# A change to a kernel

A Trainium2 kernel in raw Bass for eight cores. Each change is traced through the code before it is run; then its result is given, and at the end why.

## The reference

~~~python
import math
import jax, jax.numpy as jnp
from jax import lax
import numpy as np
D_MODEL = 1024
BATCH = 1
SEQ = 16384
DEPTH = 1
DEC_BATCH = 2
DEC_SEQ = 8192
PAST_LEN = 128
N_GROUPS = 3
WINDOWS = (128, 512, 2048)
DILATIONS = (1, 4, 16)
HEADS_PER_GROUP = 8
HEAD_DIM = 64
ATTN_WIDTH = HEADS_PER_GROUP * HEAD_DIM
QKV_WIDTH = N_GROUPS * ATTN_WIDTH
CONV_WIDTH = 512
CONV_K = 3
N_BRANCH = 2
IN_WIDTH = 3 * QKV_WIDTH + ATTN_WIDTH + 4 * CONV_WIDTH + N_BRANCH * D_MODEL
RMS_EPS = 1e-6
NEG_BIG = -1e30
kernel_name = "hybrid_dilated_attn_shortconv_encoder"
def _alibi_slopes():
    n = N_GROUPS * HEADS_PER_GROUP
    s = 2.0 ** (-8.0 * np.arange(1, n + 1) / n)
    return jnp.asarray(s.astype(np.float32).reshape(N_GROUPS, HEADS_PER_GROUP))
def _split_points():
    sizes = [QKV_WIDTH, QKV_WIDTH, QKV_WIDTH, ATTN_WIDTH,
             CONV_WIDTH, CONV_WIDTH, CONV_WIDTH, CONV_WIDTH, N_BRANCH * D_MODEL]
    return [int(v) for v in np.cumsum(sizes)[:-1]]
def _rmsnorm(x, g):
    xf = x.astype(jnp.float32)
    y = xf * lax.rsqrt(jnp.mean(xf * xf, axis=-1, keepdims=True) + RMS_EPS) * g.astype(jnp.float32)
    return y.astype(x.dtype)
def _dilated_band_attention(q, k, v, dil, radius, slopes):
    B, S, H, Dh = q.shape
    L = S // dil
    blk = radius
    nb = -(-L // blk)
    Lp = nb * blk
    def to_res(t):
        return t.reshape(B, L, dil, H, Dh).transpose(0, 2, 1, 3, 4)
    qr, kr, vr = to_res(q), to_res(k), to_res(v)
    qb = jnp.pad(qr, ((0, 0), (0, 0), (0, Lp - L), (0, 0), (0, 0))).reshape(B, dil, nb, blk, H, Dh)
    def key_windows(t):
        tp = jnp.pad(t, ((0, 0), (0, 0), (blk, blk + Lp - L), (0, 0), (0, 0)))
        tb = tp.reshape(B, dil, nb + 2, blk, H, Dh)
        return jnp.concatenate([tb[:, :, :-2], tb[:, :, 1:-1], tb[:, :, 2:]], axis=3)
    kw, vw = key_windows(kr), key_windows(vr)
    s = jnp.einsum('brnqhd,brnkhd->brhnqk', qb, kw,
                   preferred_element_type=jnp.float32) * (1.0 / math.sqrt(Dh))
    n_idx = jnp.arange(nb)[:, None, None]
    qpos = n_idx * blk + jnp.arange(blk)[None, :, None]
    kpos = (n_idx - 1) * blk + jnp.arange(3 * blk)[None, None, :]
    rel = jnp.abs(kpos - qpos)
    valid = (rel <= radius) & (kpos >= 0) & (kpos < L)
    dist = (rel * dil).astype(jnp.float32)
    bias = -slopes[:, None, None, None] * dist[None]
    s = jnp.where(valid, s + bias, NEG_BIG)
    m = jnp.max(s, axis=-1, keepdims=True)
    p = jnp.exp(s - m)
    den = jnp.sum(p, axis=-1)
    o = jnp.einsum('brhnqk,brnkhd->brnqhd', p, vw.astype(jnp.float32))
    o = o / jnp.transpose(den, (0, 1, 3, 4, 2))[..., None]
    lse = (m[..., 0] + jnp.log(den)).transpose(0, 1, 3, 4, 2)
    o = o.reshape(B, dil, Lp, H, Dh)[:, :, :L].transpose(0, 2, 1, 3, 4).reshape(B, S, H, Dh)
    lse = lse.reshape(B, dil, Lp, H)[:, :, :L].transpose(0, 2, 1, 3).reshape(B, S, H)
    return o, lse
def _layer(x, norm_g, w_in, b_gate, conv_w, w_attn_out, w_conv_out, w_o):
    B, S, _ = x.shape
    hn = _rmsnorm(x, norm_g)
    proj = jnp.einsum('bsd,de->bse', hn, w_in)
    q, k, v, z_a, hc, gb, gc, z_b, g = jnp.split(proj, _split_points(), axis=-1)
    shp = (B, S, N_GROUPS, HEADS_PER_GROUP, HEAD_DIM)
    q, k, v = q.reshape(shp), k.reshape(shp), v.reshape(shp)
    slopes = _alibi_slopes()
    outs, lses = [], []
    for gi in range(N_GROUPS):
        dil = DILATIONS[gi]
        radius = WINDOWS[gi] // (2 * dil)
        o, l = _dilated_band_attention(q[:, :, gi], k[:, :, gi], v[:, :, gi], dil, radius, slopes[gi])
        outs.append(o)
        lses.append(l)
    wts = jax.nn.softmax(jnp.stack(lses), axis=0)
    attn = jnp.einsum('gbsh,gbshd->bshd', wts, jnp.stack(outs))
    attn = attn.reshape(B, S, ATTN_WIDTH).astype(x.dtype)
    a = jnp.einsum('bsc,cd->bsd', jax.nn.silu(z_a) * attn, w_attn_out)
    u = gc * hc
    up = jnp.pad(u, ((0, 0), (1, 1), (0, 0)))
    conv = conv_w[0] * up[:, :-2] + conv_w[1] * up[:, 1:-1] + conv_w[2] * up[:, 2:]
    c = jnp.einsum('bsc,cd->bsd', jax.nn.silu(z_b) * (gb * conv), w_conv_out)
    gates = jax.nn.sigmoid(g + b_gate)
    g_a, g_c = jnp.split(gates, N_BRANCH, axis=-1)
    merged = g_a * a + g_c * c
    return x + jnp.einsum('bsd,de->bse', merged, w_o)
def setup_inputs(seed: int = 0) -> dict:
    key = jax.random.key(seed)
    ks = jax.random.split(key, 10)
    f32 = jnp.float32
    x_prompt = jax.random.normal(ks[0], (BATCH, SEQ, D_MODEL), f32)
    x_sample = jax.random.normal(ks[1], (DEC_BATCH, DEC_SEQ, D_MODEL), f32)
    norm_g = 1.0 + 0.02 * jax.random.normal(ks[2], (DEPTH, D_MODEL), f32)
    w_in = jax.random.normal(ks[3], (DEPTH, D_MODEL, IN_WIDTH), f32) * D_MODEL ** -0.5
    b_gate = 0.01 * jax.random.normal(ks[4], (DEPTH, N_BRANCH * D_MODEL), f32)
    conv_w = jax.random.normal(ks[5], (DEPTH, CONV_K, CONV_WIDTH), f32) * CONV_K ** -0.5
    w_attn_out = jax.random.normal(ks[6], (DEPTH, ATTN_WIDTH, D_MODEL), f32) * ATTN_WIDTH ** -0.5
    w_conv_out = jax.random.normal(ks[7], (DEPTH, CONV_WIDTH, D_MODEL), f32) * CONV_WIDTH ** -0.5
    w_o = jax.random.normal(ks[8], (DEPTH, D_MODEL, D_MODEL), f32) * D_MODEL ** -0.5
    final_g = 1.0 + 0.02 * jax.random.normal(ks[9], (D_MODEL,), f32)
    return {"x_prompt": x_prompt, "x_sample": x_sample, "norm_g": norm_g, "w_in": w_in,
            "b_gate": b_gate, "conv_w": conv_w, "w_attn_out": w_attn_out,
            "w_conv_out": w_conv_out, "w_o": w_o, "final_g": final_g}
def reference(x_prompt, x_sample, norm_g, w_in, b_gate, conv_w, w_attn_out, w_conv_out, w_o, final_g):
    hp, hs = x_prompt, x_sample
    for l in range(DEPTH):
        hp = _layer(hp, norm_g[l], w_in[l], b_gate[l], conv_w[l], w_attn_out[l], w_conv_out[l], w_o[l])
        hs = _layer(hs, norm_g[l], w_in[l], b_gate[l], conv_w[l], w_attn_out[l], w_conv_out[l], w_o[l])
    y_prompt = _rmsnorm(hp, final_g)
    y_sample = _rmsnorm(hs, final_g)
    return (y_prompt, y_sample)
~~~

## The kernel

This version passes the check below. Parts that the changes do not touch are left out, as marked.

~~~python
import contextlib
import numpy as np
import ml_dtypes
import concourse.bass as bass
import concourse.mybir as mybir
from concourse.bass_utils import run_bass_kernel_spmd
F32 = mybir.dt.float32
BF16 = mybir.dt.bfloat16
AF = mybir.ActivationFunctionType
ALU = mybir.AluOpType
NCORES = 8
D = 1024
INW = 9216
TOK_CORE = 4096
NOWN = 2048
XROWS = 6144
OWN0 = 1024
EPS = 1e-6
DIL = (1, 4, 16)
KTN = (17, 20, 32)
KOV = (1, 4, 16)
VB_T = 192
NT = XROWS // 128
WT = XROWS
X_BYTES = 84224
C_Q, C_K, C_V, C_ZA, C_HC, C_GB, C_GC, C_ZB, C_G = 0, 1536, 3072, 4608, 5120, 5632, 6144, 6656, 7168
CF_HB, CF_CW, CF_FL, CF_BG, CF_MH = 0, 16, 28, 32, 48
# ... lines 28 to 35 left out
    for t, base in enumerate((-64, 64)):
# ... lines 37 to 49 left out
class View:
    def __init__(self, ap2d):
        self.t = ap2d.tensor
        self.off = ap2d.offset
        self.ps = ap2d.ap[0][0]
        self.base = ap2d
    def ap(self, col, dims, p0=0, npart=128):
        return bass.AP(self.t, self.off + p0 * self.ps + col, [[self.ps, npart]] + [list(d) for d in dims])
    def cols(self, c0, n, p0=0, npart=128):
        return self.ap(c0, [[1, n]], p0, npart)
class Signal:
    def __init__(self, name, step=1):
        self.name, self.step = name, step
        self.total, self.sent, self.at = 0, 0, {}
        self.h = None
    def plan(self, key):
        self.total += self.step
        self.at[key] = self.total
    def done(self, ins, key):
        self.sent += self.step
        assert self.at[key] == self.sent, (self.name, key)
        ins.then_inc(self.h, self.step)
class Lane:
# ... lines 73 to 75 left out
    def wait_ge(self, sig, value):
        if value <= self.met.get(sig.name, 0):
            return
        self.met[sig.name] = value
        if self.held is not None:
            self.e.wait_ge(*self.held)
        self.held = (sig.h, value)
    def do(self, ins):
        if self.held is not None:
            ins._wait_ge(*self.held)
            self.held = None
        return ins
    def start(self):
        if self.held is not None:
            self.e.wait_ge(*self.held)
            self.held = None
        return self.e
    def keep(self, ins):
        self.do(ins).then_inc(self.own.h, 1)
        self.n += 1
    def wait_kept(self):
# ... lines 97 to 103 stand in the diff
        for _g in (2, 1, 0):
            for _c in (C_Q, C_K, C_V):
                WBLOCKS.append(_c + _g * 512 + _hp * 128)
        WBLOCKS.append(C_ZA + _hp * 128)
for _dt in range(4):
    WBLOCKS.append(C_G + _dt * 128)
    WBLOCKS.append(C_G + 1024 + _dt * 128)
def block_of(u, what):
# ... lines 112 to 155 stand in the diff
    nload = KOV[g] if h else 0
    out = [("ustart", u)] + [("q", u, c) for c in range(4)]
    if g == 0:
        out += [("k", u, 128 * h + 512 * c, 512) for c in range(4)]
        if not h:
            out.append(("k", u, 2048, 128))
    else:
        out += [("k", u, 512 * c, 512) for c in range(nload // 4, KTN[g] // 4)]
    out += [("v", u, t0, min(4, KTN[g] - t0)) for t0 in range(nload, KTN[g], 4)]
    if not h:
        out.append(("save", u))
# ... lines 167 to 197 left out
        done = 0
# ... lines 199 to 217 left out
        late.append(lambda values=values: values(7))
# ... lines 219 to 222 left out
def stage_c():
    out = [("cw2",), ("chunk", 1), ("x3", 0), ("x3", 1)]
    mm = [0]
    def tick(b0):
        i = mm[0]
        out.append(("out", i, b0))
        mm[0] += 1
        if i:
            out.append(("fin", i - 1))
        if i + 2 < 32:
            out.append(("x3", i + 2))
    for c in range(8):
# ... lines 235 to 238 left out
        if c + 2 < 8:
            out.append(("chunk", c + 2))
    for k in range(4):
        tick((6, 0, 2, 4)[k])
# ... lines 243 to 255 stand in the diff
        self.ov = S("s_values")
        self.gt = S("s_gateproj")
# ... lines 258 to 264 stand in the diff
        self.qk = S("s_qk")
        self.ex = S("s_exp")
        self.oa = S("s_acc_act")
        self.dn = S("s_den")
        self.th = S("s_tanh_za")
        self.tg = S("s_tanh_gate")
# ... lines 271 to 277 stand in the diff
        self.gcs = S("s_gcs")
        self.one = S("s_ones")
        self.vb = S("s_v")
        self.mk = S("s_masked")
# ... lines 282 to 286 left out
        self.xs = S("s_resid")
        self.yn = S("s_y")
        self.rstd = S("s_rstd")
# ... lines 290 to 296 stand in the diff
        self.d_gst = many("d_gst", 2)
        self.d_la, self.d_lc = many("d_la", 2), many("d_lc", 2)
        self.d_wao, self.d_wco, self.d_gx, self.d_wo = S("d_wao", 16), S("d_wco", 16), many("d_gx", 8), many("d_wo", 8)
        self.d_x3, self.d_y = many("d_x3", 4), many("d_y", 4)
# ... lines 301 to 317 stand in the diff
                (self.d_w[n] if n < 8 else self.d_cw[n - 8]).plan(("cw", n))
            elif kind == "stat":
                self.sq.plan(a[0])
# ... lines 321 to 337 stand in the diff
            elif kind == "conv2":
# ... lines 339 to 349 stand in the diff
                self.step_of[ct, c] = k
            elif kind == "store":
                self.d_gcs[a[0] % 2].plan(a[0])
            elif kind == "w":
                self.d_w[a[0] % 8].plan(a[0])
# ... lines 355 to 423 left out
        self.fin_no = {key: n for n, key in enumerate(self.gst.at)}
        self.av_no = {key: n for n, key in enumerate(self.ov.at)}
        self.av_keys = list(self.ov.at)
# ... lines 427 to 437 stand in the diff
        if use[0] == "v":
            return self.vb, self.vb.at[use]
        if use[0] == "za":
            return self.thz, self.thz.at[use[1:]]
        return self.qk, self.qk.at[use]
    def merge_read(self, use):
        sig = self.tg if use[0] == "gate" else self.sg
        return sig, sig.at[use[1:]]
def build_program():
    nc = bass.Bass("TRN2", target_bir_lowering=False)
    xw = nc.dram_tensor("xw", [XROWS, D], F32, kind="ExternalInput")
    w_in = nc.dram_tensor("w_in", [INW, D], F32, kind="ExternalInput")
    w_ao = nc.dram_tensor("w_ao", [512, D], F32, kind="ExternalInput")
    w_co = nc.dram_tensor("w_co", [512, D], F32, kind="ExternalInput")
    w_o = nc.dram_tensor("w_o", [D, D], F32, kind="ExternalInput")
# ... lines 453 to 456 left out
    et_d = nc.dram_tensor("etab", [24 * 128, 256], BF16, kind="ExternalInput")
# ... lines 458 to 462 left out
    S = Signals()
    with contextlib.ExitStack() as es:
        def sb(name, shape, dt):
            return es.enter_context(nc.sbuf_tensor(name, shape, dt))
        hnT_t = sb("hnT", [128, 8 * WT], BF16)
# ... lines 468 to 470 left out
        cf_t = sb("cf", [128, 64], F32)
        stat_t = sb("stat", [128, 32], F32)
# ... lines 473 to 477 left out
        hnT, wbf, etv, cf, stat = View(hnT_t[:]), View(wbf_t[:]), View(et_t[:]), View(cf_t[:]), View(stat_t[:])
        patc, patt, ident = View(cbf_t[:, 0:128]), View(patt_t[:]), View(cbf_t[:, 128:256])
        def xb(boff, nbytes, dt):
            a = X_t[:, boff // 2:(boff + nbytes) // 2]
            return View(a.bitcast(F32) if dt == F32 else a)
        def bank(b, nb=1):
# ... lines 484 to 490 stand in the diff
        hcs_ = [xb(58368 + 2048 * i, 2048, F32) for i in range(2)]
        sz_ = [xb(62464 + 2048 * i, 2048, F32) for i in range(2)]
        ca = xb(66560, 2064, F32)
        gcs_ = [xb(68736 + 1040 * i, 1040, BF16) for i in range(2)]
        gb = xb(70912, 4096, F32)
        xn_ = [xb(75008 + 2048 * i, 2048, BF16) for i in range(4)]
        junk = xb(81920, 2048, BF16)
        qt_ = [xb(24576 * i, 4096, BF16) for i in range(2)]
        kt_ = [xb(24576 * i + 4096, 8192, BF16) for i in range(2)]
        vb_ = [xb(24576 * i + 12288, 12288, BF16) for i in range(2)]
        vb32_ = [xb(24576 * i + 12288, 12288, F32) for i in range(2)]
        acc = xb(49152, 16384, F32)
        pr_ = [xb(65536 + 2048 * i, 2048, BF16) for i in range(3)]
        rsc_ = [xb(71680 + 2048 * i, 2048, F32) for i in range(2)]
        th_ = [xb(75776 + 2048 * i, 2048, F32) for i in range(2)]
        gst_ = [xb(79872 + 1024 * i, 1024, BF16) for i in range(2)]
        wao, wco = xb(0, 8192, BF16), xb(8192, 8192, BF16)
        GA_ = [xb(16384, 4096, BF16), xb(40960, 4096, BF16)]
        GC_ = [xb(20480, 4096, BF16), xb(45056, 4096, BF16)]
# ... lines 510 to 517 left out
        def conv_cols(k):
            sc, ct, c = CONV[k]
            a0 = 1 if c == 0 else 0
            return ct, c, a0, (513 - a0 if c == 7 else 512 - a0)
# ... lines 522 to 527 left out
        def k_start(g, h):
            return OWN0 + NOWN * h - 64 * DIL[g]
# ... lines 530 to 532 left out
            if g == 1:
                return dst.ap(128 * c, [[512, 4], [1, 128]]) if per else dst.ap(512 * c, [[128, 4], [1, 128]]), [[1, 4], [4, 128]]
            return dst.ap(2048 * (c // 4) + 32 * (c % 4), [[128, 16], [1, 32]]), [[1, 16], [16, 32]]
# ... lines 536 to 544 stand in the diff
        def sync_program(e):
            sp = Lane(e)
            for st in STAGE_A + STAGE_B + STAGE_C:
# ... lines 548 to 560 stand in the diff
                    ct, c, a0, n = conv_cols(k)
                    sp.wait_ge(S.gcs, S.gcs.at[k])
                    S.d_gcs[k % 2].done(sp.start().dma_start(
                        out=bass.AP(gc_d, ct * 128 * TOK_CORE + 512 * c - 1 + a0, [[TOK_CORE, 128], [1, n]]),
                        in_=gcs_[k % 2].cols(0, n)), k)
                elif kind == "etab":
# ... lines 567 to 569 left out
                    for g in range(3):
                        src = bass.AP(et_d, (g * 8 + 2 * hp) * 128 * 256, [[256, 128], [128 * 256, 2], [1, 256]])
                        S.d_e[hp % 2].done(sp.start().dma_start(
                            out=etv.ap((hp % 2) * 1536 + g * 512, [[256, 2], [1, 256]]), in_=src), (hp, g))
                elif kind == "ustart":
                    u = a[0]
                    hp, h, g = UNITS[u]
                    if h:
                        sp.wait_ge(S.d_ks[g], S.d_ks[g].at[u - 3])
                        if u >= 2:
                            sp.wait_ge(S.sc, S.sc.at[u - 2, 7])
# ... lines 581 to 585 left out
                elif kind == "save":
                    u = a[0]
                    hp, h, g = UNITS[u]
                    t0 = KTN[g] - KOV[g]
# ... lines 590 to 610 left out
                elif kind == "chunk":
# ... lines 612 to 620 left out
                    for hp in range(4):
                        key = (6 * hp + 3 * h + 2, cc)
                        k = S.fin_no[key] % 2
                        sp.wait_ge(S.d_gst[k], S.d_gst[k].at[key])
# ... lines 625 to 645 left out
                elif kind == "fin":
                    i = a[0]
                    sp.wait_ge(S.yn, S.yn.at[i])
                    S.d_y[i % 4].done(sp.start().dma_start(
                        out=bass.AP(y_d, 128 * i * D, [[D, 128], [1, D]]), in_=x3_[i % 4].base), i)
# ... lines 651 to 654 left out
        def gpsimd_program(e):
            po = Lane(e, S.pool_own)
            nstat = [0]
            def weights(sig, key, dst, col):
                sig.done(po.start().dma_start(out=dst, in_=bass.AP(w_in, col * D, [[D, 128], [1, D]])), key)
            def inverse_rms(sum_sig, key, out_sig):
                c0 = 3 * (nstat[0] % 8)
                nstat[0] += 1
# ... lines 663 to 679 stand in the diff
                    inverse_rms(S.sq, a[0], S.rstd)
                elif kind == "out":
                    inverse_rms(S.sq2, a[0], S.rstd2)
                elif kind == "w":
                    b = a[0]
                    if b < 8:
                        po.wait_ge(S.cp, S.cp.at[S.step_of[b // 4, 7], "edge"])
                    else:
                        po.wait_ge(S.pj, S.pj.at[S.last_piece[b - 8]])
                    weights(S.d_w[b % 8], b, wbf.cols((b % 8) * 1024, 1024), WBLOCKS[b])
                elif kind == "cw1":
                    po.wait_ge(S.ov, S.ov.at[LAST_U - 1, 7])
                    S.d_wao.done(po.start().dma_start(out=wao.ap(0, [[D, 4], [1, D]]),
                                                      in_=bass.AP(w_ao, 0, [[D, 128], [128 * D, 4], [1, D]])), 0)
                    S.d_wco.done(po.start().dma_start(out=wco.ap(0, [[D, 4], [1, D]]),
                                                      in_=bass.AP(w_co, 0, [[D, 128], [128 * D, 4], [1, D]])), 0)
                elif kind == "cw2":
                    po.wait_ge(S.ov, S.ov.total)
                    for i in range(8):
                        dt, j = 4 + i // 2, i % 2
                        weights(S.d_gx[i], 0, gx_[i].base, C_G + 1024 * j + dt * 128)
                    po.wait_ge(S.gst, S.gst.total)
                    for dt in range(8):
                        S.d_wo[dt].done(po.start().dma_start(out=wo_[dt].base,
                                                             in_=bass.AP(w_o, dt * 128 * D, [[D, 128], [1, D]])), 0)
# ... lines 705 to 725 stand in the diff
                sig, v = S.piece_read(S.piece_use[n - 4]) if n >= 4 else SA_LAST[b]
                pe.wait_ge(sig, v)
                return b
            def merge_bank(use):
                n = S.merge_no[use]
                b = n % 6
                if n >= 6:
                    sig, v = S.merge_read(S.merge_use[n - 6])
                elif b in PB_LAST:
                    sig, v = PB_LAST[b]
                else:
                    sig, v = S.ex, S.ex.total
                pe.wait_ge(sig, v)
                return b
# ... lines 740 to 775 stand in the diff
                kind, a = st[0], st[1:]
                if kind in ("q", "k"):
                    u = a[0]
                    hp, h, g = UNITS[u]
                    if kind == "q":
                        t0, n = OWN0 + NOWN * h + 512 * a[1], 512
                    else:
                        t0, n = k_start(g, h) + a[1], a[2]
                    wait_tokens(t0, n)
                    w = piece_weights(block_of(u, kind))
                    b = piece_bank(st)
                    S.pj.done(project(b, w, t0, n), st)
                elif kind == "v":
                    u, t0, n = a
# ... lines 790 to 796 left out
                    for tt in range(n):
                        for kt in range(8):
                            ins = pe.do(e.matmul(bank(b).cols(tt * 128, 128), lhsT=hnT.ap(kt * WT + first[tt], [[d, 128]]),
                                                 rhs=w.cols(kt * 128, 128), start=(kt == 0), stop=(kt == 7)))
                    S.pj.done(ins, st)
                elif kind == "s":
# ... lines 803 to 813 left out
                    else:
                        for b in (2, 3):
                            pe.wait_ge(*SA_LAST[b])
                    for b2 in range(2):
                        bi = 2 * j + b2
                        for t, tk in enumerate(tiles_of(g, quad, bi)):
                            for hh in range(2):
                                ins = pe.do(e.matmul(
# ... lines 822 to 825 left out
                    S.sc.done(ins, a)
                elif kind == "av":
# ... lines 828 to 836 left out
                            pe.wait_ge(S.d_vl[u % 2], S.d_vl[u % 2].at[u])
                    if n >= 2:
                        key = S.av_keys[n - 2]
# ... lines 840 to 846 stand in the diff
                        for b2 in range(2):
                            for t, tk in enumerate(tiles_of(g, quad, 2 * j + b2)):
                                ins = pe.do(e.matmul(
# ... lines 850 to 853 left out
                    S.ov.done(ins, a)
                elif kind == "fin1":
# ... lines 856 to 859 left out
                    S.pj.done(project(b, w, OWN0 + NOWN * h + 512 * cc, 512), ("za",) + a)
            for st in STAGE_C:
                kind, a = st[0], st[1:]
                if kind == "gate":
# ... lines 864 to 871 left out
                    bk = merge_bank(st)
                    S.gt.done(project(bk, w, OWN0 + 512 * c, 512), a)
                elif kind == "br":
                    c, dt, j = a
                    m = c % 2
                    w, src = ((wao, GA_[m]), (wco, GC_[m]))[j]
                    pe.wait_ge(*((S.d_wao, 16), (S.d_wco, 16))[j])
                    sig = (S.d_la, S.d_lc)[j][m]
                    pe.wait_ge(sig, sig.at[c])
                    bk = merge_bank(st)
                    for ct in range(4):
                        ins = pe.do(e.matmul(bank(bk).cols(0, 512), lhsT=w.cols(ct * D + dt * 128, 128),
                                             rhs=src.cols(ct * 512, 512), start=(ct == 0), stop=(ct == 3)))
                    S.br.done(ins, a)
                elif kind == "out":
# ... lines 887 to 898 left out
                    for nh in range(2):
                        for dt in range(8):
                            if i == 0 and nh == 0:
                                pe.wait_ge(S.d_wo[dt], 16)
                            ins = pe.do(e.matmul(bank(b0 + nh).cols(0, 512),
                                                 lhsT=hnT.cols(dt * WT + m * 512 + r * 128, 128),
                                                 rhs=wo_[dt].cols(nh * 512, 512), start=(dt == 0), stop=(dt == 7)))
                        S.wo.done(ins, (i, nh))
        def scalar_program(e):
            ac = Lane(e, S.act_own)
            nstat = [0]
# ... lines 910 to 916 stand in the diff
                kind, a = st[0], st[1:]
# ... lines 918 to 936 stand in the diff
                            ac.wait_ge(S.ed, S.ed.at[k - 2])
                    ac.wait_ge(S.cp, S.cp.at[k, "hc"])
                    S.hc.done(copy(hcs.base, bank(bh).cols(0, 512)), k)
                    ac.wait_ge(S.cp, S.cp.at[k, "zb"])
                    S.sz.done(ac.do(e.activation(out=sz.base, in_=bank(bz).cols(0, 512), func=AF.Silu)), k)
                elif kind == "conv2":
# ... lines 943 to 949 stand in the diff
            for st in STAGE_B:
                kind, a = st[0], st[1:]
                if kind in ("q", "k"):
# ... lines 953 to 956 left out
                    if u >= 2:
                        ac.wait_ge(S.sc, S.sc.at[u - 2, 7])
                        hp2, h2, g2 = UNITS[u - 2]
                        if kind == "k" and not h2:
                            ac.wait_ge(S.d_ks[g2], S.d_ks[g2].at[u - 2])
                    elif u == 0:
                        ac.wait_ge(S.nm, S.nm.total)
                    else:
                        ac.wait_ge(S.gcs, S.gcs.total)
                    ac.wait_ge(S.pj, S.pj.at[st])
# ... lines 967 to 973 left out
                elif kind == "s":
# ... lines 975 to 977 left out
                    if n >= 3:
                        ac.wait_ge(S.ov, S.ov.at[S.s_keys[n - 3]])
                    else:
                        ac.wait_ge(S.gcs, S.gcs.total)
                        for k in range(2):
                            ac.wait_ge(S.d_gcs[k], S.d_gcs[k].total)
                    for hh in range(2):
                        ac.wait_ge(S.sc, S.sc.at[a])
                        S.ex.done(ac.do(e.activation(out=prv.cols(hh * 512, 512), in_=bank(2 + hh).cols(0, 512),
                                                     func=AF.Exp, scale=0.125)), a + (hh,))
                elif kind == "av" and UNITS[a[0]][2] == 2:
# ... lines 989 to 991 left out
                    if u >= 3:
                        ac.wait_ge(S.gst, S.gst.at[u - 1, 3])
                    ac.wait_ge(S.ov, S.ov.at[a])
                    S.oa.done(copy(acc.ap(4 * quad + 2 * j, [[NOWN, 2], [1, 2], [16, 128]]),
                                   bank(6 + n % 2).ap(0, [[256, 2], [128, 2], [1, 128]])), a)
                elif kind == "fin1":
                    u, cc = a
                    k = S.fin_no[a] % 2
                    if S.fin_no[a] >= 2:
                        ac.wait_ge(S.gst, S.gst.at[S.fin_keys[S.fin_no[a] - 2]])
                    ac.wait_ge(S.oacc, S.oacc.at[u, 2 * cc + 1])
# ... lines 1003 to 1005 left out
                    ac.wait_ge(S.pj, S.pj.at[("za",) + a])
                    S.th.done(ac.do(e.activation(out=th_[k].base, in_=bank(b).cols(0, 512), func=AF.Tanh, scale=0.5)), a)
            for st in STAGE_C:
                kind, a = st[0], st[1:]
                if kind == "gate":
# ... lines 1011 to 1013 left out
                    if 8 * c + dt >= 2:
                        ac.wait_ge(S.mg, S.mg.at[divmod(8 * c + dt - 2, 8)])
                    b = S.merge_no[st] % 6
                    ac.wait_ge(S.gt, S.gt.at[a])
                    S.tg.done(ac.do(e.activation(out=t.base, in_=bank(b).cols(0, 512), func=AF.Tanh,
                                                 bias=cf.cols(CF_HB + 8 * j + dt, 1), scale=0.5)), a)
                elif kind == "out":
                    i = a[0]
                    if i >= 1:
                        ac.wait_ge(S.sq2, S.sq2.at[i - 1])
                    ac.wait_ge(S.xs, S.xs.at[i])
                    square_sum(x3_[i % 4].base, junk.base, S.sq2, i)
        def vector_program(e):
# ... lines 1027 to 1029 left out
            def inverse_rms_col():
                c0 = 3 * (nstat[0] % 8)
                nstat[0] += 1
                return stat.cols(c0 + 2, 1)
# ... lines 1034 to 1040 stand in the diff
                    dv.wait_ge(S.d_c, 16)
                    for k in range(2):
                        ins = dv.do(e.tensor_scalar(out=patt.cols(64 * k, 64), in0=patc.cols(64 * k, 64),
                                                    scalar1=cf.cols(CF_FL + 3 * k, 1), scalar2=1.0,
                                                    op0=ALU.mult, op1=ALU.add))
                    S.cst.done(ins, "patt")
                elif kind == "norm":
                    i = a[0]
# ... lines 1049 to 1065 stand in the diff
                    S.u.done(dv.do(e.tensor_tensor(out=U.cols(2, 512), in0=bank(bg).cols(0, 512), in1=hcs.base,
                                                   op=ALU.mult)), k)
                elif kind == "conv2":
# ... lines 1069 to 1081 stand in the diff
                        dv.wait_ge(S.ed, S.ed.at[k])
                    cw0, cw1, cw2 = (cf.cols(CF_CW + ct * 3 + j, 1) for j in range(3))
                    cav = ca.cols(0, n)
                    dv.wait_ge(S.u, S.u.at[k])
                    dv.keep(e.tensor_scalar(out=cav, in0=U.cols(a0 + 1, n), scalar1=cw1, scalar2=None, op0=ALU.mult))
                    dv.wait_kept()
                    dv.keep(e.scalar_tensor_tensor(out=cav, in0=U.cols(a0, n), scalar=cw0, in1=cav,
                                                   op0=ALU.mult, op1=ALU.add))
                    dv.wait_kept()
                    dv.keep(e.scalar_tensor_tensor(out=cav, in0=U.cols(a0 + 2, n), scalar=cw2, in1=cav,
# ... lines 1092 to 1101 left out
            for st in STAGE_B:
                kind, a = st[0], st[1:]
                if kind == "ustart":
# ... lines 1105 to 1113 left out
                    elif u == 0:
                        dv.wait_ge(S.nm, S.nm.total)
# ... lines 1116 to 1118 left out
                    dv.wait_ge(S.cst, S.cst.at["patt"])
# ... lines 1120 to 1122 left out
                elif kind == "v":
                    u, t0, n = a
# ... lines 1125 to 1230 left out
def kernel(x_prompt, x_sample, norm_g, w_in, b_gate, conv_w, w_attn_out, w_conv_out, w_o, final_g):
# ... lines 1232 to 1248 left out
    bg = np.asarray(b_gate, np.float32)[0].reshape(16, 128).T
    cw = np.asarray(conv_w, np.float32)[0].reshape(3, 4, 128).transpose(2, 1, 0).reshape(128, 12)
    cbf = np.ascontiguousarray(np.concatenate([_CACHE["pat"], _CACHE["idn"]], axis=1))
    in_maps = []
    for (sid, t0, S) in lay:
# ... lines 1254 to 1271 left out
~~~

## The check

Each version is built for the chip and then run in the instruction-level simulator with its race detector on. The run must end, and the outputs must be finite and agree with the reference within bounds. A version can fail by a data race, a semaphore race, a deadlock, NaN or inf, wrong values, a read of memory that it has not written, or a refusal by the build. The simulator fills memory that was never written with NaN and refuses most reads of bytes that still belong to an earlier tile.

## Change 1, to the kernel above

~~~diff
--- before.py
+++ after.py
@@ -97,7 +97,9 @@
         self.wait_ge(self.own, self.n)
 TILES = [8, 9, 10, 11, 7] + list(range(12, 41)) + list(range(0, 7)) + list(range(41, 48))
 UNITS = [(hp, h, g) for hp in range(4) for h in range(2) for g in (2, 1, 0)]
-CONV = [(sc, ct, c) for sc in range(4) for ct in range(4) for c in (2 * sc, 2 * sc + 1)]
+CONV = [(0, 0, 0), (0, 1, 0), (0, 0, 1), (0, 1, 1), (0, 2, 0), (0, 3, 0), (0, 2, 1), (0, 3, 1)]
+CONV += [(sc, ct, c) for sc in range(1, 4) for ct in range(4) for c in (2 * sc, 2 * sc + 1)]
+ROLES = ("hc", "gc", "zb", "gb")
 WBLOCKS = []
 for _hp in range(4):
     for _h in range(2):
@@ -112,44 +114,34 @@
     hp, h, g = UNITS[u]
     return (hp * 2 + h) * 10 + (9 if what == "za" else 3 * (2 - g) + "qkv".index(what))
 def stage_a():
-    out = []
-    ev = []
-    for i in range(9, NT):
-        for sk, rank, kind in ((0, 0, "load"), (3, 1, "stat"), (3.7, 2, "norm"), (5.3, 3, "tr"), (5.4, 4, "ht")):
-            ev.append((i + sk, -rank, i, kind))
-    ev.sort()
-    pos = 0
-    out += [("load", 0), ("cw", 0, 0), ("consts",)]
-    out += [("load", i) for i in range(1, 5)]
-    out += [("stat", 0), ("stat", 1), ("norm", 0), ("tr", 0), ("stat", 2), ("cw", 0, 1)]
-    out += [("norm", 1), ("tr", 1), ("ht", 0), ("stat", 3), ("cw", 0, 2)]
-    out += [("norm", 2), ("tr", 2), ("ht", 1), ("stat", 4), ("cw", 0, 3)]
-    out += [("norm", 3), ("tr", 3), ("ht", 2), ("norm", 4), ("ht", 3)]
-    out += [("load", i) for i in range(5, 9)]
-    for i in range(5, 8):
-        out += [("stat", i), ("norm", i)]
-    out += [("cw", 1, j) for j in range(4)]
-    for k in range(32):
+    out = [("load", 0), ("gain",), ("load", 1), ("load", 2), ("load", 3), ("load", 4), ("consts",)]
+    for i in range(5):
+        out += [("stat", i), ("cw", 0, i) if i < 4 else ("cw", 1, 0), ("norm", i), ("hT", i)]
+        if i == 2:
+            out += [("load", 5), ("load", 6)]
+    out += [("load", i) for i in range(7, 14)]
+    out += [("cw", 1, 1), ("conv1", 0), ("stat", 5), ("stat", 6), ("cw", 1, 2), ("cw", 1, 3), ("norm", 5), ("hT", 5),
+            ("norm", 6), ("hT", 6), ("conv2", 0), ("store", 0)]
+    out += [("stat", 7), ("stat", 8), ("norm", 7), ("hT", 7), ("conv1", 1), ("norm", 8), ("hT", 8), ("load", 14)]
+    out += [("cw", ct, j) for ct in (2, 3) for j in range(4)]
+    out += [("conv2", 1), ("store", 1)]
+    stat, norm = 9, 9
+    for k in range(2, 32):
         out.append(("conv1", k))
-        if k == 0:
-            out += [("tr", 4), ("ht", 4)]
-        out.append(("conv2", k))
-        if k == 0:
-            out += [("stat", 8), ("norm", 8)]
-            out += [("cw", ct, j) for ct in (2, 3) for j in range(4)]
-            for i in range(5, 9):
-                out += [("tr", i), ("ht", i)]
-        else:
-            out.append(("store", k - 1))
-            while pos < len(ev) and ev[pos][0] <= 21.5 + (k - 7) * 1.3:
-                out.append((ev[pos][3], ev[pos][2]))
-                pos += 1
+        while stat < NT and 2 + (stat - 10) / 1.35 <= k:
+            out.append(("stat", stat))
+            stat += 1
+        out += [("conv2", k), ("store", k)]
+        while norm < NT and 2 + (norm - 9) / 1.35 <= k:
+            out += [("norm", norm), ("hT", norm)]
+            if norm + 6 < NT:
+                out.append(("load", norm + 6))
+            norm += 1
         if k == 25:
             out += [("w", b) for b in range(3)]
         if k == 27:
             out += [("w", 3)]
-    out.append(("store", 31))
-    out += [(e[3], e[2]) for e in ev[pos:]]
+    assert stat == NT and norm == NT
     return out
 def pieces(u):
     hp, h, g = UNITS[u]
@@ -243,13 +235,14 @@
     out.append(("fin", 31))
     return out
 STAGE_A, STAGE_B, STAGE_C = stage_a(), stage_b(), stage_c()
+def x_slot(i):
+    return i if i < 8 else 8 + i % 6
 class Signals:
     def __init__(self):
         self.made = []
         def S(name, step=1):
             self.made.append(Signal(name, step))
             return self.made[-1]
-        self.tr = S("s_tr")
         self.cp = S("s_convproj")
         self.pj = S("s_proj")
         self.sc = S("s_scores")
@@ -258,7 +251,6 @@
         self.br = S("s_branch")
         self.wo = S("s_outproj")
         self.sq = S("s_square")
-        self.hta = S("s_hT_act")
         self.hc = S("s_hc")
         self.sz = S("s_silu")
         self.ea = S("s_edge_act")
@@ -271,7 +263,6 @@
         self.sq2 = S("s_square_out")
         self.cst = S("s_consts")
         self.nm = S("s_norm")
-        self.htd = S("s_hT_dve")
         self.u = S("s_u")
         self.gz = S("s_gz")
         self.ed = S("s_edge_dve")
@@ -290,7 +281,8 @@
         self.rstd2 = S("s_rstd_out")
         self.act_own, self.dve_own, self.pool_own = S("s_act_own"), S("s_dve_own"), S("s_pool_own")
         many = lambda name, n: [S("%s%d" % (name, i), 16) for i in range(n)]
-        self.d_xa, self.d_w, self.d_cw = many("d_xa", 6), many("d_w", 8), many("d_cw", 8)
+        self.d_xa, self.d_w, self.d_cw = many("d_xa", 14), many("d_w", 8), many("d_cw", 8)
+        self.d_hT = many("d_hT", 4)
         self.d_c, self.d_c2, self.d_gb, self.d_fg = S("d_c", 16), S("d_c2", 16), S("d_gb", 16), S("d_fg", 16)
         self.d_gcs, self.d_e = many("d_gcs", 2), many("d_e", 2)
         self.d_kl, self.d_vl, self.d_ks, self.d_vs = many("d_kl", 2), many("d_vl", 2), many("d_ks", 3), many("d_vs", 3)
@@ -301,17 +293,18 @@
         self.count()
     def count(self):
         self.hT = {}
-        self.conv_use, self.piece_use, self.merge_use = [], [], []
+        self.piece_use, self.merge_use = [], []
         self.step_of = {}
         self.last_piece = {}
         for st in STAGE_A + STAGE_B + STAGE_C:
             kind, a = st[0], st[1:]
             if kind == "load":
-                self.d_xa[a[0] % 6].plan(a[0])
+                self.d_xa[x_slot(a[0])].plan(a[0])
+            elif kind == "gain":
+                self.d_gb.plan(0)
             elif kind == "consts":
-                self.cst.plan("half")
                 self.cst.plan("patt")
-                for s in (self.d_c, self.d_c2, self.d_gb):
+                for s in (self.d_c, self.d_c2):
                     s.plan(0)
             elif kind == "cw":
                 n = 4 * a[0] + a[1]
@@ -321,17 +314,14 @@
                 self.rstd.plan(a[0])
             elif kind == "norm":
                 self.nm.plan(a[0])
-            elif kind == "tr":
-                self.tr.plan(a[0])
-            elif kind == "ht":
-                sig = self.htd if (a[0] < 9 and a[0] % 2) else self.hta
+            elif kind == "hT":
+                sig = self.d_hT[a[0] % 4]
                 sig.plan(a[0])
                 self.hT[TILES[a[0]]] = (sig, sig.at[a[0]])
             elif kind == "conv1":
                 k = a[0]
                 for what in ("hc", "gc", "zb"):
                     self.cp.plan((k, what))
-                    self.conv_use.append((k, what))
                 self.hc.plan(k)
                 self.u.plan(k)
                 self.sz.plan(k)
@@ -339,11 +329,9 @@
                 k = a[0]
                 sc, ct, c = CONV[k]
                 self.cp.plan((k, "gb"))
-                self.conv_use.append((k, "gb"))
                 self.gz.plan(k)
                 if c in (0, 7):
                     self.cp.plan((k, "edge"))
-                    self.conv_use.append((k, "edge"))
                     self.ea.plan(k)
                     self.ed.plan(k)
                 self.gcs.plan(k)
@@ -427,11 +415,9 @@
         self.s_no = {key: n for n, key in enumerate(self.sc.at)}
         self.s_keys = list(self.sc.at)
         self.piece_no = {key: n for n, key in enumerate(self.piece_use)}
-        self.conv_no = {key: n for n, key in enumerate(self.conv_use)}
         self.merge_no = {key: n for n, key in enumerate(self.merge_use)}
         self.fin_keys = list(self.gst.at)
-    def conv_read(self, use):
-        k, what = use
+    def conv_read(self, k, what):
         sig = {"hc": self.hc, "gc": self.u, "zb": self.sz, "gb": self.gz, "edge": self.ed}[what]
         return sig, sig.at[k]
     def piece_read(self, use):
@@ -484,7 +470,8 @@
             return View(ps_t[:, 512 * b:512 * (b + nb)])
         def bank_bf(b):
             return View(ps_t[:, 512 * b:512 * (b + 1)].bitcast(BF16))
-        xa = [xb(4096 * i, 4096, F32) for i in range(6)]
+        xa = [View(hnT_t[:, kt * WT + 4096:kt * WT + 6144].bitcast(F32)) for kt in range(8)]
+        xa += [xb(4096 * i, 4096, F32) for i in range(6)]
         cw = [View(wbf_t[:, i * 1024:(i + 1) * 1024]) for i in range(8)] + [xb(24576 + 2048 * i, 2048, BF16) for i in range(8)]
         U_ = [xb(40960 + 2064 * i, 2064, F32) for i in range(4)]
         GZ_ = [xb(49216 + 2056 * i, 2056, F32) for i in range(4)]
@@ -536,9 +523,10 @@
         def unit_ready(u):
             p = [x for x in pieces(u) if x[0] in "qkv"]
             return [x for x in p if x[0] != "v"][-1], [x for x in p if x[0] == "v"][-1]
-        def scores_bank(n):
-            return 2
-        SA_LAST = {b: S.conv_read([u for n, u in enumerate(S.conv_use) if (n + 1) % 6 == b][-1]) for b in range(6)}
+        def conv_bank(k, what):
+            return 4 * ((k + 1) % 2) if what == "edge" else 4 * (k % 2) + ROLES.index(what)
+        SA_LAST = {4 * (k % 2) + j: S.conv_read(k, what) for k in (30, 31) for j, what in enumerate(ROLES)}
+        SA_LAST[0] = S.conv_read(31, "edge")
         PB_RING = (1, 4, 5, 0)
         PB_LAST = {b: S.piece_read([u for n, u in enumerate(S.piece_use) if PB_RING[n % 4] == b][-1]) for b in PB_RING}
         LAST_U = len(UNITS) - 1
@@ -548,13 +536,19 @@
                 kind, a = st[0], st[1:]
                 if kind == "load":
                     i = a[0]
-                    if i >= 6:
+                    if i >= 14:
                         sp.wait_ge(S.nm, S.nm.at[i - 6])
-                    S.d_xa[i % 6].done(sp.start().dma_start(
-                        out=xa[i % 6].base, in_=bass.AP(xw, TILES[i] * 128 * D, [[D, 128], [1, D]])), i)
+                    S.d_xa[x_slot(i)].done(sp.start().dma_start(
+                        out=xa[x_slot(i)].base, in_=bass.AP(xw, TILES[i] * 128 * D, [[D, 128], [1, D]])), i)
+                elif kind == "hT":
+                    i = a[0]
+                    sp.wait_ge(S.nm, S.nm.at[i])
+                    S.d_hT[i % 4].done(sp.start().dma_start_transpose(
+                        out=hnT.ap(TILES[i] * 128, [[WT, 8], [1, 128]]), in_=xn_[i % 4].base), i)
                 elif kind == "consts":
                     S.d_c.done(e.dma_start(out=cbf_t[:], in_=cbf_d.ap()), 0)
                     S.d_c2.done(e.dma_start(out=cf.cols(CF_CW, 32), in_=cfp_d.ap()), 0)
+                elif kind == "gain":
                     S.d_gb.done(e.dma_start(out=gb.base, in_=bass.AP(gvec, 0, [[0, 128], [1, D]])), 0)
                 elif kind == "store":
                     k = a[0]
@@ -663,17 +657,15 @@
                 po.wait_ge(sum_sig, sum_sig.at[key])
                 po.keep(e.tensor_scalar(out=stat.cols(c0 + 1, 1), in0=stat.cols(c0, 1), scalar1=1.0 / D,
                                         scalar2=EPS, op0=ALU.mult, op1=ALU.add))
-                po.wait_ge(S.cst, S.cst.at["half"])
                 po.wait_kept()
                 out_sig.done(po.do(e.tensor_tensor(out=stat.cols(c0 + 2, 1), in0=stat.cols(c0 + 1, 1),
                                                    in1=cf.cols(CF_MH, 1), op=ALU.pow)), key)
+            po.keep(e.memset(cf.cols(CF_MH, 1), -0.5))
             for st in STAGE_A + STAGE_B + STAGE_C:
                 kind, a = st[0], st[1:]
                 if kind == "cw":
                     ct, j = a
                     n = 4 * ct + j
-                    if n == 1:
-                        po.wait_ge(S.d_xa[3], 16)
                     weights(S.d_w[n] if n < 8 else S.d_cw[n - 8], ("cw", n), cw[n].base,
                             (C_HC, C_GC, C_ZB, C_GB)[j] + ct * 128)
                 elif kind == "stat":
@@ -705,21 +697,13 @@
         def tensor_program(e):
             pe = Lane(e)
             def wait_tokens(t0, n):
-                for sig in (S.hta, S.htd):
-                    need = [S.hT[t][1] for t in range(t0 // 128, (t0 + n - 1) // 128 + 1) if S.hT[t][0] is sig]
-                    if need:
-                        pe.wait_ge(sig, max(need))
+                for t in range(t0 // 128, (t0 + n - 1) // 128 + 1):
+                    pe.wait_ge(*S.hT[t])
             def project(bk, w, t0, n, c0=0):
                 for kt in range(8):
                     ins = pe.do(e.matmul(bank(bk).cols(c0, n), lhsT=w.cols(kt * 128, 128), rhs=hnT.cols(kt * WT + t0, n),
                                          start=(kt == 0), stop=(kt == 7)))
                 return ins
-            def conv_bank(use):
-                n = S.conv_no[use]
-                if n >= 6:
-                    sig, v = S.conv_read(S.conv_use[n - 6])
-                    pe.wait_ge(sig, v)
-                return (n + 1) % 6
             def piece_bank(use):
                 n = S.piece_no[use]
                 b = PB_RING[n % 4]
@@ -740,36 +724,42 @@
             def piece_weights(b):
                 pe.wait_ge(S.d_w[b % 8], S.d_w[b % 8].at[b])
                 return View(wbf_t[:, (b % 8) * 1024:(b % 8 + 1) * 1024])
-            def transposes(i):
-                bk = 6 + i % 2
-                if i == 0:
-                    pe.wait_ge(S.d_c, 16)
-                if i >= 2:
-                    pe.wait_ge(*S.hT[TILES[i - 2]])
-                pe.wait_ge(S.nm, S.nm.at[i])
-                for kt in range(8):
-                    ins = pe.do(e.transpose(out=bank_bf(bk).cols(kt * 128, 128), in_=xn_[i % 4].cols(kt * 128, 128),
-                                            identity=ident.base))
-                S.tr.done(ins, i)
+            def conv_weights(ct, what):
+                n = 4 * ct + ROLES.index(what)
+                sig = S.d_w[n] if n < 8 else S.d_cw[n - 8]
+                pe.wait_ge(sig, sig.at["cw", n])
+                return cw[n]
+            def conv_free(k, what):
+                if k >= 2:
+                    pe.wait_ge(*S.conv_read(k - 2, what))
+                if what == "hc" and k >= 1 and k - 1 in S.ed.at:
+                    pe.wait_ge(*S.conv_read(k - 1, "edge"))
+            FIRST = [("hc", 0), ("hc", 1), ("gc", 0), ("gc", 1), ("hc", 2), ("gc", 2), ("zb", 0), ("zb", 1), ("hc", 3),
+                     ("gc", 3), ("zb", 2), ("zb", 3), ("gb", 0), ("gb", 1), ("gb", 2), ("gb", 3)]
             for st in STAGE_A:
                 kind, a = st[0], st[1:]
-                if kind == "tr":
-                    transposes(a[0])
+                if kind == "conv1" and a[0] == 0:
+                    for what, t in FIRST:
+                        w = conv_weights(0, what)
+                        wait_tokens(OWN0 + 128 * t, 128)
+                        ins = project(conv_bank(0, what), w, OWN0 + 128 * t, 128, 128 * t)
+                        if t == 3:
+                            S.cp.done(ins, (0, what))
                 elif kind in ("conv1", "conv2"):
                     k = a[0]
                     sc, ct, c = CONV[k]
                     s = OWN0 + 512 * c
-                    for j, what in ((0, "hc"), (1, "gc"), (2, "zb")) if kind == "conv1" else ((3, "gb"),):
-                        n = 4 * ct + j
+                    for what in () if k == 0 else ROLES[:3] if kind == "conv1" else ROLES[3:]:
+                        w = conv_weights(ct, what)
                         wait_tokens(s, 512)
-                        sig = S.d_w[n] if n < 8 else S.d_cw[n - 8]
-                        pe.wait_ge(sig, sig.at["cw", n])
-                        b = conv_bank((k, what))
-                        S.cp.done(project(b, cw[n], s, 512), (k, what))
+                        conv_free(k, what)
+                        S.cp.done(project(conv_bank(k, what), w, s, 512), (k, what))
                     if kind == "conv2" and c in (0, 7):
                         tok = OWN0 - 1 if c == 0 else OWN0 + TOK_CORE
                         wait_tokens(tok, 1)
-                        b = conv_bank((k, "edge"))
+                        if k >= 1:
+                            pe.wait_ge(*S.conv_read(k - 1, "hc"))
+                        b = conv_bank(k, "edge")
                         project(b, cw[4 * ct], tok, 1, 0)
                         S.cp.done(project(b, cw[4 * ct + 1], tok, 1, 1), (k, "edge"))
             for st in STAGE_B:
@@ -840,7 +830,7 @@
                         sig = S.oa if UNITS[key[0]][2] == 2 else S.oacc
                         pe.wait_ge(sig, sig.at[key])
                     else:
-                        pe.wait_ge(*S.hT[TILES[46 + n]])
+                        pe.wait_ge(*SA_LAST[6 + n])
                     pe.wait_ge(S.mk, S.mk.at[u, i, 1])
                     prv = pr_[S.s_no[a] % 3]
                     for hh in range(2):
@@ -910,7 +900,8 @@
             def square_sum(src, out, sig, key):
                 c0 = 3 * (nstat[0] % 8)
                 nstat[0] += 1
-                sig.done(ac.do(e.activation(out=out, in_=src, func=AF.Square, accum_out=stat.cols(c0, 1))), key)
+                sig.done(ac.do(e.activation(out=out, in_=src, func=AF.Square, scale=1.0 / 32,
+                                           accum_out=stat.cols(c0, 1))), key)
             def copy(out, in_):
                 return ac.do(e.activation(out=out, in_=in_, func=AF.Copy))
             for st in STAGE_A:
@@ -918,19 +909,13 @@
                 if kind == "stat":
                     i = a[0]
                     if i >= 4:
-                        ac.wait_ge(S.tr, S.tr.at[i - 4])
-                    ac.wait_ge(S.d_xa[i % 6], S.d_xa[i % 6].at[i])
-                    square_sum(xa[i % 6].base, xn_[i % 4].base, S.sq, i)
-                elif kind == "ht" and not (a[0] < 9 and a[0] % 2):
-                    i = a[0]
-                    ac.wait_ge(S.tr, S.tr.at[i])
-                    S.hta.done(copy(hnT.ap(TILES[i] * 128, [[WT, 8], [1, 128]]),
-                                    bank_bf(6 + i % 2).ap(0, [[128, 8], [1, 128]])), i)
+                        ac.wait_ge(*S.hT[TILES[i - 4]])
+                    ac.wait_ge(S.d_xa[x_slot(i)], S.d_xa[x_slot(i)].at[i])
+                    square_sum(xa[x_slot(i)].base, xn_[i % 4].base, S.sq, i)
                 elif kind == "conv1":
                     k = a[0]
                     hcs, sz = hcs_[k % 2], sz_[k % 2]
-                    bh = (S.conv_no[k, "hc"] + 1) % 6
-                    bz = (S.conv_no[k, "zb"] + 1) % 6
+                    bh, bz = conv_bank(k, "hc"), conv_bank(k, "zb")
                     if k >= 2:
                         ac.wait_ge(S.gz, S.gz.at[k - 2])
                         if k - 2 in S.ed.at:
@@ -943,7 +928,7 @@
                     k = a[0]
                     hcs = hcs_[k % 2]
                     if CONV[k][2] in (0, 7):
-                        be = (S.conv_no[k, "edge"] + 1) % 6
+                        be = conv_bank(k, "edge")
                         ac.wait_ge(S.u, S.u.at[k])
                         ac.wait_ge(S.cp, S.cp.at[k, "edge"])
                         S.ea.done(copy(hcs.cols(0, 1), bank(be).cols(0, 1)), k)
@@ -1034,7 +1019,6 @@
             for st in STAGE_A:
                 kind, a = st[0], st[1:]
                 if kind == "consts":
-                    S.cst.done(dv.do(e.memset(cf.cols(CF_MH, 1), -0.5)), "half")
                     dv.wait_ge(S.d_c2, 16)
                     dv.keep(e.tensor_scalar(out=cf.cols(CF_HB, 16), in0=cf.cols(CF_BG, 16), scalar1=0.5,
                                             scalar2=None, op0=ALU.mult))
@@ -1049,17 +1033,12 @@
                     if i == 0:
                         dv.wait_ge(S.d_gb, 16)
                     dv.wait_ge(S.rstd, S.rstd.at[i])
-                    S.nm.done(dv.do(e.scalar_tensor_tensor(out=xn_[i % 4].base, in0=xa[i % 6].base, scalar=inverse_rms_col(),
+                    S.nm.done(dv.do(e.scalar_tensor_tensor(out=xn_[i % 4].base, in0=xa[x_slot(i)].base, scalar=inverse_rms_col(),
                                                            in1=gb.base, op0=ALU.mult, op1=ALU.mult)), i)
-                elif kind == "ht" and a[0] < 9 and a[0] % 2:
-                    i = a[0]
-                    dv.wait_ge(S.tr, S.tr.at[i])
-                    S.htd.done(dv.do(e.tensor_copy(out=hnT.ap(TILES[i] * 128, [[WT, 8], [1, 128]]),
-                                                   in_=bank_bf(6 + i % 2).ap(0, [[128, 8], [1, 128]]))), i)
                 elif kind == "conv1":
                     k = a[0]
                     U, hcs = U_[CONV[k][1]], hcs_[k % 2]
-                    bg = (S.conv_no[k, "gc"] + 1) % 6
+                    bg = conv_bank(k, "gc")
                     dv.wait_kept()
                     dv.wait_ge(S.hc, S.hc.at[k])
                     dv.wait_ge(S.cp, S.cp.at[k, "gc"])
@@ -1069,13 +1048,13 @@
                     k = a[0]
                     ct, c, a0, n = conv_cols(k)
                     U, GZ, hcs, sz, gcs = U_[ct], GZ_[ct], hcs_[k % 2], sz_[k % 2], gcs_[k % 2]
-                    bb = (S.conv_no[k, "gb"] + 1) % 6
+                    bb = conv_bank(k, "gb")
                     dv.wait_ge(S.sz, S.sz.at[k])
                     dv.wait_ge(S.cp, S.cp.at[k, "gb"])
                     S.gz.done(dv.do(e.tensor_tensor(out=GZ.cols(1, 512), in0=bank(bb).cols(0, 512), in1=sz.base,
                                                     op=ALU.mult)), k)
                     if c in (0, 7):
-                        be = (S.conv_no[k, "edge"] + 1) % 6
+                        be = conv_bank(k, "edge")
                         dv.wait_ge(S.ea, S.ea.at[k])
                         S.ed.done(dv.do(e.tensor_tensor(out=U.cols(1 if c == 0 else 514, 1), in0=bank(be).cols(1, 1),
                                                         in1=hcs.cols(0, 1), op=ALU.mult)), k)
~~~

### Trace

1. The hunks, in order.
 - CONV is reordered for its first eight steps, and ROLES is added.
 - `stage_a` is rewritten: new kinds "gain" and "hT", with "tr" and "ht" gone.
 - `x_slot` is added. Signals `tr`, `hta`, `htd` go, `d_xa` grows to 14, and `d_hT[4]` is new. `cst "half"` goes.
 - `xa` slots 0..7 move into hnT columns 4096..6143 of each kt; slots 8..13 sit at X bytes 0..24575.
 - `conv_bank` becomes fixed (four banks per parity), with the edge in the other parity's hc bank; `SA_LAST` is rebuilt.
 - SP issues transposing DMAs from `xn_` into hnT.
 - Pool memsets CF_MH itself, and a wait before `cw` 1 goes.
 - PE gets `conv_weights`, `conv_free` and FIRST; av 0 and 1 wait on `SA_LAST[6+n]`.
 - ACT's `square_sum` gains `scale=1.0 / 32`. ACT and DVE drop their hT copies and use the new banks.

2. x slots. `8 + i % 6` sends i=8 to 10, 11 to 13, 12 to 8, 14 to 10. Load 14 waits `nm.at[8]`, and slot 10 was held by 8. Load 47 waits nm 41, and 47%6 = 41%6 = 5. Slots 0..7 are loaded once.
 Could a transposed write hit a live x tile there? Columns 4096 up are token tiles 32 up. TILES[i]=i+7 for i=5..33, so tile 32 is i=25, and that hT waits `nm.at[25]`. DVE is FIFO, so norms 0..7 have read by then, and each norm follows its square sum through `sq` and `rstd`. Closed.

3. xn reuse. Stat i writes `xn_[i%4]` after `ac.wait_ge(*S.hT[TILES[i - 4]])`, the full increment of that DMA. The next hT on the same `d_hT[i%4]` waits nm i, which follows stat i, so two DMAs never share a semaphore in flight. All transposes are issued from SP, so there is one transpose stream, and the wait that the Trainium skill's DMA page requires between two transposing streams does not arise. The type is bf16 with 128 partitions; xn starts at 75008 = 32·2344, and the destination steps 256 bytes per tile. The helper's own operand checks are not printed.

4. Could the list deadlock? Each engine follows the same list, so waits that name earlier entries, or work of the same entry that does not wait back, close no cycle.
 - conv1 0 needs tiles 8..11 (i=0..3), and its edge needs tile 7 (i=4). All come earlier.
 - k=2 needs i=5..8; hT 8 is earlier.
 - k=9, c=3, needs tiles 20..23, i=13..16. By the end of k=8, norm-9 ≤ 8.1, so up to i=17.
 - k=25 needs i=29..33; by the end of k=24, norm-9 ≤ 29.7, so up to 38.
 - Final norm 47: 2+38/1.35 = 30.1 ≤ 31, so the assertion holds.
 - Stat 10 at k=2 needs hT 6 and load 10, both earlier.
 No cycle among the printed waits.

5. PSUM banks. k=0: hc 0, gc 1, zb 2, gb 3, edge 4. k=1: hc 4, so conv1 1 must wait for ed[0]; `if what == "hc" and k >= 1 and k - 1 in S.ed.at` does so. The edge of k=1 uses bank 0 after `conv_read(0,"hc")`, and k=2's hc waits ed[1]. k=31's edge lies in bank 0, and `SA_LAST[0]` is ed(31). The other banks wait two steps back on their readers.
 FIRST opens four column groups per bank one after another, each finished before the next starts there, so clearing bits harms nothing. Its increments run hc, gc, zb, gb, which is the planned order ahead of (0,"edge"). Closed.

6. Stage B. av 0 and 1 lose the wait on hT 46 and 47. It also ordered PE behind those tiles, and th/gst lie over xn (75776 and 79872 against 75008..83199). Does another wait cover the DMA reads of xn for i=44..47? Tiles 44..47 are needed by the K pieces of unit 3 (tokens 2048..6143). Whether those precede fin1 of unit 2 depends on lines 167 to 222, which are left out. Open, and it concerns a time after unit 0's scores.

7. CF_MH. The memset is `po.keep`, and `wait_kept` precedes the pow read. The parameter DMA covers columns 16..47 and CF_MH is 48. Closed.

8. The square sum. Is `scale=1.0 / 32` offset elsewhere? ACTIVATE computes func(scale·in), so the accumulator now holds sum(x²)/1024, about 1 rather than about 1024. Its reader is Pool's `tensor_scalar(... scalar1=1.0 / D, scalar2=EPS, op0=ALU.mult, op1=ALU.add)`, which the diff keeps as context. It divides by 1024 again, giving about 0.00098 + 1e-6. The power -0.5 gives about 32 instead of 1. The norm then uses `scalar=inverse_rms_col()` times `gb`; neither the gain DMA's source nor the host code changes. hn is therefore 32 times too large. The same `square_sum` feeds `sq2`, so the final norm is affected too.

9. What does that produce first? q and k each grow 32-fold, so scores grow 1024-fold. The reference's q has deviation near 1 (w_in is scaled by D^-0.5), so a 64-term dot product is near 8, and after 0.125 near 1. The changed kernel gives arguments near 1000. ACT's exp is `func=AF.Exp, scale=0.125` straight from the bank, with no maximum subtracted. fp32 exp overflows above about 88, so a large share of `prv` is inf in unit 0. Later, inf times zero in the masks, or inf over inf in the normalisation, gives NaN. Even a clamped exp would leave wrong values.

10. Weighing. The slot, bank, list and semaphore changes close. The xn question in step 6 is undecided and would arise later than the first exp. The doubled division by D is certain on every schedule and first shows as inf out of exp. The forecast is a failure with inf or NaN; finite wrong values is the nearest alternative, and a build refusal of the transposing DMA's operands cannot be excluded from the printed code.

Verdict before the run: it produces NaN or inf (chance of passing: 3 in 100).

### Result

The version produced NaN or inf.

~~~text
NonfiniteError: dt.float32@ps_set+1024:[[4096, 128], [1, 512]]_acted has 22934 nonfinite elements, 34.9945068359375%
~~~

## Trying a fix

Steps 8 and 9 found it: `ps_set+1024` is bank 2, where Exp reads head-0 scores, with 22934 of 65536 elements nonfinite. One division must go; setting Pool's `scalar1` to 1.0 keeps the new ACT scale and serves both `sq` and `sq2`.

~~~diff
--- before.py
+++ after.py
@@ -656,5 +656,5 @@
                 nstat[0] += 1
                 po.wait_ge(sum_sig, sum_sig.at[key])
-                po.keep(e.tensor_scalar(out=stat.cols(c0 + 1, 1), in0=stat.cols(c0, 1), scalar1=1.0 / D,
+                po.keep(e.tensor_scalar(out=stat.cols(c0 + 1, 1), in0=stat.cols(c0, 1), scalar1=1.0,
                                         scalar2=EPS, op0=ALU.mult, op1=ALU.add))
                 po.wait_kept()
~~~

With the scale 1/32 squared being exactly 1/1024, the accumulator already holds the mean square, so adding EPS and taking the power gives the intended inverse for both norms. No count or space changes. The remaining risk is the one of step 6: a transpose's read of `xn_` against the first writes of `th_`, `rsc_` or `gst_`. Whether unit 3's K pieces precede those writes and cover it stays open, but a pass is expected. Chance of passing: 87 in 100.

The patched version passed the check.

The run confirms the arithmetic in the simulator (the patched version was not run on a chip). The patch cures the fault, keeps the change's ACT scale and adds no wait. Dropping `scale=1.0 / 32` in `square_sum` would mend the same thing. The pass does not prove that unit 3's K pieces order the `xn_` reads before later writes: that question rested on left-out lines, and no hunk was tested alone.

## Why change 1 failed

The Trainium skill's ScalarE page says that ACTIVATE computes func(scale · in + bias), so a scale inside Square reaches the sum squared. The code supplies the rest of the rule: one mean needs one division by D. Before the change, `square_sum` had no scale and Pool's `scalar1=1.0 / D` was that one division. A chip would be harmed too (not run): hnT would be 32 times wrong whatever exp does.

The trace in hindsight. The forecast was right, by the right cause. Step 8 decided it, and step 9 followed it to exp in unit 0, consistent with the bank in the message.

Step 6 is false in "the K pieces of unit 3 (tokens 2048..6143)". Unit 3 has h = 1 and g = 2, so `nload` is 16 and its pieces run over range(4, 8): tokens 4096..6143. Tiles 44..47 still lie inside.

Step 6 rested on left-out lines. The patched version keeps that access and passes, which settles the xn doubt for the simulator only. The operand checks of the transposing DMA, left open in step 3, refused nothing: the patched version was built and ran.

To carry over. When a change puts a scale inside an activation that feeds an accumulator, work out what the function makes of it (Square squares it) and follow the sum to every reader, to see that no factor, such as the division by the row width, is applied twice or lost.
